# A change to a kernel

A Trainium2 kernel in Tile. Each change is traced through the code before it is run; then its result is given, and at the end why.

## The inputs

From the reference program:

~~~python
D_MODEL = 1024
BATCH = 1
SEQ = 2048
DEPTH = 1
CONV_CH = D_MODEL // 4
CONV_GROUPS = 4
CONV_WIDTH = 31
RET_VDIM = 64
RET_KDIM = RET_VDIM // 2
RET_HEADS = (3 * D_MODEL // 8) // RET_VDIM
RET_CHUNK = 128
ATT_HDIM = 64
ATT_HEADS = (3 * D_MODEL // 8) // ATT_HDIM
DILATED_BRANCHES = ((128, 1), (512, 4), (2048, 16))
ATT_BLOCK = 128
N_BUCKETS = 32
MAX_DISTANCE = 2048
D_FF = 4 * D_MODEL
EPS = 1e-6
ROPE_BASE = 10000.0
NEG_INF = -1e30
RET_W = RET_HEADS * RET_VDIM
ATT_W = ATT_HEADS * ATT_HDIM
MIX_W = CONV_CH + RET_W + ATT_W
IN_SIZES = (2 * CONV_CH, RET_HEADS * RET_KDIM, RET_HEADS * RET_KDIM, RET_W, RET_W, ATT_W, ATT_W, ATT_W)
IN_W = sum(IN_SIZES)
IN_SPLITS = [sum(IN_SIZES[:i + 1]) for i in range(len(IN_SIZES) - 1)]
kernel_name = "hybrid_conv_retention_dilated_attn"
F32 = jnp.float32
_drawn_inputs = setup_inputs
def setup_inputs(seed: int = 0) -> dict:
    key = jax.random.key(seed)
    ks = jax.random.split(key, 15)
    nrm = lambda k, shape: jax.random.normal(k, shape, F32)
    return {
        "x": nrm(ks[0], (BATCH, SEQ, D_MODEL)),
        "norm1_g": 1.0 + 0.02 * nrm(ks[1], (DEPTH, D_MODEL)),
        "w_in": nrm(ks[2], (DEPTH, D_MODEL, IN_W)) * D_MODEL ** -0.5,
        "conv_w": nrm(ks[3], (DEPTH, CONV_WIDTH, CONV_CH)) * CONV_WIDTH ** -0.5,
        "conv_b": 0.02 * nrm(ks[4], (DEPTH, CONV_CH)),
        "conv_g": 1.0 + 0.02 * nrm(ks[5], (DEPTH, CONV_CH)),
        "ret_g": 1.0 + 0.02 * nrm(ks[6], (DEPTH, RET_W)),
        "q_g": 1.0 + 0.02 * nrm(ks[7], (DEPTH, ATT_HDIM)),
        "k_g": 1.0 + 0.02 * nrm(ks[8], (DEPTH, ATT_HDIM)),
        "w_out": nrm(ks[9], (DEPTH, MIX_W, D_MODEL)) * MIX_W ** -0.5,
        "norm2_g": 1.0 + 0.02 * nrm(ks[10], (DEPTH, D_MODEL)),
        "w_ff1": nrm(ks[11], (DEPTH, D_MODEL, D_FF)) * D_MODEL ** -0.5,
        "w_ff2": nrm(ks[12], (DEPTH, D_FF, D_MODEL)) * D_FF ** -0.5,
        "rel_bias": 0.1 * nrm(ks[13], (N_BUCKETS, ATT_HEADS)),
    }
def setup_inputs(seed=0):
    import zlib
    import numpy as np
    out = dict(_drawn_inputs(seed))
    spreads = {}
    factors = {'norm1_g': 3.174,
     'conv_b': 19.315,
     'conv_g': 60.84,
     'ret_g': 7.328,
     'q_g': 8.0,
     'k_g': 8.0,
     'norm2_g': 10.65,
     'rel_bias': 23.417}
    for name, (base, spread) in spreads.items():
        noise = np.random.default_rng([zlib.crc32(name.encode()), seed]).standard_normal(out[name].shape)
        drawn = base * np.exp(spread * noise) if base else spread * noise
        out[name] = __import__('jax').numpy.asarray(drawn.astype(out[name].dtype))
    for name, factor in factors.items():
        out[name] = (out[name] * factor).astype(out[name].dtype)
    return out
~~~

## The kernel

This version passes the check below. Parts that the changes do not touch are left out, as marked.

~~~python
import math
from contextlib import ExitStack
import numpy as np
import concourse.bass as bass
from concourse import mybir
from concourse._compat import with_exitstack
F32 = mybir.dt.float32
F32R = mybir.dt.float32r
I32 = mybir.dt.int32
AF = mybir.ActivationFunctionType
ALU = mybir.AluOpType
AX = mybir.AxisListType
PSUM = bass.MemoryType.PSUM
DRAM = bass.MemoryType.DRAM
P = 128
D = 1024
KT = D // P
S = 2048
NT = S // P
FF = 4096
NF = FF // P
CONV = 256
TAPS = 31
HEADS = 6
W3 = 384
EPS = 1e-6
DILS = (1, 4, 16)
BIG = 1e30
TW = 384
HALF = 1024
GRP = 2
CH = 512
@with_exitstack
def kernel_body(ctx, tc, x, xT, w_in, g1, g2, conv_w, conv_b, conv_g, ret_g, qk_g,
                             w_out, w_ff1, w_ff2, rel_bias, ident_c, bands_c, rope_c, decay_c,
                             causal_c, groups_c, outT):
    nc = tc.nc
    const = ctx.enter_context(tc.tile_pool(name="const", bufs=1))
    small = ctx.enter_context(tc.tile_pool(name="small", bufs=4))
    dram = ctx.enter_context(tc.tile_pool(name="dram", bufs=1, space=DRAM))
    qkT_d = [dram.tile([P, 2, S], F32, name=f"qkT_d{p}") for p in range(3)]
    v_d = dram.tile([S, W3], F32, name="v_d")
    o_d = [[dram.tile([S, 132], F32, name=f"o_d{b}_{p}") for p in range(3)] for b in range(3)]
    mix_d = [[dram.tile([P, HALF], F32, name=f"mix_d{k}_{h}") for h in range(2)] for k in range(KT)]
    band_d = dram.tile([HEADS * 3, P * TW], F32, name="band_d")
    def load_const(src, shape, name):
        t = const.tile(shape, F32, name=name)
        nc.sync.dma_start(out=t[:], in_=src)
        return t
    ident = load_const(ident_c, [P, P], "ident")
    ones = const.tile([P, 1], F32, name="ones")
    nc.vector.memset(ones[:], 1.0)
    g1t = load_const(g1, [P, KT], "g1t")
    rstd = const.tile([P, NT], F32, name="rstd")
    rhalf = const.tile([P, NT], F32, name="rhalf")
    def rsqrt(y, x, n):
        b = small.tile([P, n], I32, tag=f"nb{n}", name="nb")
        t = small.tile([P, n], F32, tag=f"nt{n}", name="nt")
        nc.vector.tensor_scalar(out=b[:], in0=x.bitcast(I32), scalar1=1, scalar2=None,
                                op0=ALU.logical_shift_right)
        nc.vector.tensor_scalar(out=y.bitcast(I32), in0=b[:], scalar1=-1, scalar2=0x5F3759DF,
                                op0=ALU.mult, op1=ALU.add)
        for _ in range(3):
            nc.vector.tensor_tensor(out=t[:], in0=y, in1=x, op=ALU.mult)
            nc.vector.scalar_tensor_tensor(out=t[:], in0=t[:], scalar=-0.5, in1=y,
                                           op0=ALU.mult, op1=ALU.mult)
            nc.vector.scalar_tensor_tensor(out=y, in0=t[:], scalar=1.5, in1=y,
                                           op0=ALU.add, op1=ALU.mult)
    def bc(ap, shape, axis):
        return ap.unsqueeze(axis).to_broadcast(shape)
    psA = ctx.enter_context(tc.tile_pool(name="psA", bufs=2, space=PSUM))
    mixers = ExitStack()
    consA = mixers.enter_context(tc.tile_pool(name="consA", bufs=1))
    hp = mixers.enter_context(tc.tile_pool(name="hp", bufs=6))
    xp = mixers.enter_context(tc.tile_pool(name="xp", bufs=2))
    wp = mixers.enter_context(tc.tile_pool(name="wp", bufs=48))
    wsp = mixers.enter_context(tc.tile_pool(name="wsp", bufs=6))
    def load_a(src, shape, name):
        t = consA.tile(shape, F32, name=name)
        nc.sync.dma_start(out=t[:], in_=src)
        return t
    def split_weights(c0, n, pool, tag, stage):
        hi, lo = [], []
        for k in range(KT):
            a = pool.tile([P, n], F32R, tag=tag, name=f"whi{c0}_{k}")
            b = pool.tile([P, n], F32R, tag=tag, name=f"wlo{c0}_{k}")
            raw = stage.tile([P, n], F32, tag="raw" + tag, name=f"wraw{c0}_{k}")
            nc.sync.dma_start(out=raw[:], in_=w_in[k * P:(k + 1) * P, c0:c0 + n])
            nc.scalar.activation(out=a[:], in_=raw[:], func=AF.Copy, scale=g1t[:, k:k + 1])
            nc.vector.scalar_tensor_tensor(out=b[:], in0=raw[:], scalar=g1t[:, k:k + 1],
                                           in1=a[:].bitcast(F32), op0=ALU.mult, op1=ALU.subtract)
            hi.append(a)
            lo.append(b)
        return hi, lo
    xsrc = xT.rearrange("(k p) t -> p k t", p=P)
    def load_x(i):
        xs = xp.tile([P, KT, P], F32, tag="xs", name="xs")
        nc.sync.dma_start(out=xs[:], in_=xsrc[:, :, P * i:P * (i + 1)])
        return xs
    def load_xn(i):
        xn = cvp.tile([P, D], F32, tag="xn", name="xn")
        nc.sync.dma_start(out=xn[:], in_=x[i * P:(i + 1) * P, :])
        return xn
    def split_x(xs):
        hh = hp.tile([P, KT, P], F32R, tag="h", name="hh")
        hl = hp.tile([P, KT, P], F32R, tag="h", name="hl")
        nc.scalar.activation(out=hh[:], in_=xs[:], func=AF.Copy)
        nc.vector.tensor_tensor(out=hl[:], in0=xs[:], in1=hh[:].bitcast(F32), op=ALU.subtract)
        return hh, hl
    def gemm(ps, hs, ws):
        hh, hl = hs
        wh, wl = ws
        for k in range(KT):
            for m, (a, b) in enumerate(((hh, wh), (hh, wl), (hl, wh))):
                nc.tensor.matmul(ps, a[:, k, :], b[k][:], start=(k == 0 and m == 0), stop=(k == KT - 1 and m == 2))
    first = ExitStack()
    cvw = first.enter_context(tc.tile_pool(name="cvw", bufs=16))
    cvs = first.enter_context(tc.tile_pool(name="cvs", bufs=4))
    qkp = first.enter_context(tc.tile_pool(name="qkp", bufs=2))
    conv = ExitStack()
    cvp = conv.enter_context(tc.tile_pool(name="cvp", bufs=2, side="right"))
    cv1 = conv.enter_context(tc.tile_pool(name="cv1", bufs=1, side="right"))
    def bias_bands():
        rb = cv1.tile([33, HEADS], F32, name="rb")
        nc.vector.memset(rb[:], 1.0)
        nc.sync.dma_start(out=rb[0:32, :], in_=rel_bias)
        for b in range(3):
            bands = qkp.tile([33, TW], F32, tag="raw", name="bands", bufs=4)
            nc.sync.dma_start(out=bands[:], in_=bands_c[:, b, :])
            for h in range(HEADS):
                pb = psA.tile([P, 512], F32, tag="pt", name="pb")
                nc.tensor.matmul(pb[:, :TW], rb[:, h:h + 1].to_broadcast([33, P]), bands[:],
                                 start=True, stop=True)
                bt = qkp.tile([P, TW], F32, tag="raw", name="bt", bufs=4)
                nc.scalar.activation(out=bt[:], in_=pb[:, :TW], func=AF.Copy)
                nc.sync.dma_start(out=band_d[h * 3 + b].rearrange("(q w) -> q w", w=TW), in_=bt[:])
    x_first = [load_x(0)]
    w_conv = split_weights(0, 2 * CONV, cvw, "cw", cvs)
    xn_first = [load_xn(0)]
    x_first.append(load_x(1))
    xn_first.append(load_xn(1))
    w_att = [split_weights(1664 + g * W3, W3, wp, "w", wsp) for g in range(3)]
    bias_bands()
    cwt = cv1.tile([P, 2, TAPS], F32, name="cwt")
    nc.sync.dma_start(out=cwt[:], in_=conv_w)
    cbt = cv1.tile([P, 2], F32, name="cbt")
    nc.sync.dma_start(out=cbt[:], in_=conv_b)
    cgh = cv1.tile([P, 2], F32, name="cgh")
    nc.sync.dma_start(out=cgh[:], in_=conv_g)
    nc.vector.tensor_scalar(out=cgh[:], in0=cgh[:], scalar1=0.5, scalar2=None, op0=ALU.mult)
    grp = cv1.tile([P, 2], F32, name="grp")
    nc.sync.dma_start(out=grp[:], in_=groups_c[:, 0:2])
    cbufs = []
    gq = cv1.tile([P, 64], F32, name="gq")
    gk = cv1.tile([P, 64], F32, name="gk")
    nc.sync.dma_start(out=gk[:], in_=qk_g[1])
    nc.sync.dma_start(out=gq[:], in_=qk_g[0])
    nc.vector.scalar_tensor_tensor(out=gq[:], in0=gq[:], scalar=-0.125, in1=gk[:],
                                   op0=ALU.mult, op1=ALU.mult)
    def conv_chunk(c):
        cbuf = cbufs[c]
        accs = [cvp.tile([P, CH], F32, tag=f"acc{j}", name=f"acc{j}", bufs=1) for j in range(2)]
        for w in range(TAPS):
            for j in range(2):
                src = cbuf[:, j, w:w + CH]
                if w == 0:
                    nc.vector.tensor_scalar(out=accs[j][:], in0=src, scalar1=cwt[:, j, 0:1],
                                            scalar2=cbt[:, j:j + 1], op0=ALU.mult, op1=ALU.add)
                else:
                    nc.vector.scalar_tensor_tensor(out=accs[j][:], in0=src, scalar=cwt[:, j, w:w + 1],
                                                   in1=accs[j][:], op0=ALU.mult, op1=ALU.add)
            if w % 3 == 2:
                yield
        pm = psA.tile([P, 512], F32, tag="o", name="pm")
        for j in range(2):
            sq = cvp.tile([P, CH], F32, tag="sqc", name="sqc", bufs=1)
            nc.scalar.activation(out=sq[:], in_=accs[j][:], func=AF.Square)
            for q in range(4):
                nc.tensor.matmul(pm[:, (j * 4 + q) * 2:(j * 4 + q) * 2 + 2], sq[:, q * P:(q + 1) * P],
                                 grp[:], start=True, stop=True)
        ms = small.tile([P, 16], F32, tag="msc", name="msc")
        nc.vector.tensor_scalar(out=ms[:], in0=pm[:, 0:16], scalar1=EPS, scalar2=None, op0=ALU.add)
        rc = small.tile([P, 16], F32, tag="rc", name="rc")
        rsqrt(rc[:], ms[:], 16)
        yield
        for j in range(2):
            pr = psA.tile([P, 512], F32, tag="pt", name="pr")
            for q in range(4):
                for g in range(2):
                    cc = (j * 4 + q) * 2 + g
                    nc.tensor.matmul(pr[g * 64:(g + 1) * 64, q * P:(q + 1) * P],
                                     rc[:, cc:cc + 1].to_broadcast([P, 64]), ident[:],
                                     start=True, stop=True)
            hn = accs[j]
            nc.vector.scalar_tensor_tensor(out=hn[:], in0=accs[j][:], scalar=cgh[:, j:j + 1], in1=pr[:],
                                           op0=ALU.mult, op1=ALU.mult)
            th = cvp.tile([P, CH], F32, tag="thc", name="thc", bufs=1)
            nc.scalar.activation(out=th[:], in_=hn[:], func=AF.Tanh)
            nc.vector.scalar_tensor_tensor(out=th[:], in0=th[:], scalar=1.0, in1=hn[:],
                                           op0=ALU.add, op1=ALU.mult)
            nc.sync.dma_start(out=mix_d[j][c // 2][:, (c % 2) * CH:(c % 2 + 1) * CH], in_=th[:])
        yield
    def conv_part(i):
        xs = x_first[i] if i < 2 else load_x(i)
        hs = split_x(xs)
        xn = xn_first[i] if i < 2 else load_xn(i)
        ms = small.tile([P, 1], F32, tag="ms1", name="ms")
        nc.scalar.activation(out=xn[:], in_=xn[:], func=AF.Square, accum_out=ms[:])
        nc.vector.tensor_scalar(out=ms[:], in0=ms[:], scalar1=1.0 / D, scalar2=EPS, op0=ALU.mult, op1=ALU.add)
        rsqrt(rstd[:, i:i + 1], ms[:], 1)
        nc.vector.tensor_scalar(out=rhalf[:, i:i + 1], in0=rstd[:, i:i + 1], scalar1=0.5, scalar2=None,
                                op0=ALU.mult)
        ps = psA.tile([P, 512], F32, tag="mm", name="ps")
        gemm(ps[:], hs, w_conv)
        aa = cvp.tile([P, CONV], F32, tag="aa", name="aa")
        nc.scalar.activation(out=aa[:], in_=ps[:, 0:CONV], func=AF.Copy, scale=rhalf[:, i:i + 1])
        th = cvp.tile([P, CONV], F32, tag="th", name="th")
        nc.scalar.activation(out=th[:], in_=ps[:, CONV:2 * CONV], func=AF.Tanh, scale=rhalf[:, i:i + 1])
        nc.vector.scalar_tensor_tensor(out=aa[:], in0=th[:], scalar=1.0, in1=aa[:],
                                       op0=ALU.add, op1=ALU.mult)
        pt = psA.tile([P, 512], F32, tag="pt", name="ptc")
        for j in range(2):
            nc.tensor.transpose(pt[:, j * P:(j + 1) * P], aa[:, j * P:(j + 1) * P], ident[:])
        if i % 4 == 0:
            cbuf = cvp.tile([P, 2, TAPS - 1 + CH], F32, tag="cbuf", name="cbuf")
            if i == 0:
                nc.vector.memset(cbuf[:, :, 0:TAPS - 1], 0.0)
            else:
                nc.gpsimd.tensor_copy(out=cbuf[:, :, 0:TAPS - 1], in_=cbufs[-1][:, :, CH:CH + TAPS - 1])
            cbufs.append(cbuf)
        t0 = TAPS - 1 + (i % 4) * P
        nc.scalar.activation(out=cbufs[-1][:, :, t0:t0 + P],
                             in_=pt[:, 0:2 * P].rearrange("p (j t) -> p j t", j=2), func=AF.Copy)
        return hs
    def att_part(i, hs):
        qk = []
        ss = small.tile([P, 2 * HEADS], F32, tag="ssq", name="ssq")
        for s in range(2):
            ps = psA.tile([P, 512], F32, tag="mm", name="ps")
            gemm(ps[:, :W3], hs, w_att[s])
            raw = qkp.tile([P, W3], F32, tag="raw", name="raw", bufs=4)
            nc.scalar.activation(out=raw[:], in_=ps[:, :W3], func=AF.Copy, scale=rstd[:, i:i + 1])
            sq = qkp.tile([P, W3], F32, tag="sqq", name="sqq")
            nc.scalar.activation(out=sq[:], in_=raw[:], func=AF.Square)
            nc.vector.tensor_reduce(out=ss[:, s * HEADS:(s + 1) * HEADS],
                                    in_=sq[:].rearrange("p (h d) -> p h d", h=HEADS), axis=AX.X, op=ALU.add)
            qk.append(raw)
            yield
        ps = psA.tile([P, 512], F32, tag="mm", name="ps")
        gemm(ps[:, :W3], hs, w_att[2])
        vt = qkp.tile([P, W3], F32, tag="vt", name="vt")
        nc.scalar.activation(out=vt[:], in_=ps[:, :W3], func=AF.Copy, scale=rstd[:, i:i + 1])
        nc.sync.dma_start(out=v_d[i * P:(i + 1) * P, :], in_=vt[:])
        ms = small.tile([P, 12], F32, tag="ms12", name="ms12")
        nc.vector.tensor_scalar(out=ms[:], in0=ss[:], scalar1=1.0 / 64, scalar2=EPS,
                                op0=ALU.mult, op1=ALU.add)
        rq = small.tile([P, 12], F32, tag="rq", name="rq")
        rsqrt(rq[:], ms[:], 12)
        for s in range(2):
            v3 = qk[s][:].rearrange("p (h d) -> p h d", h=HEADS)
            nc.vector.tensor_tensor(out=v3, in0=v3, in1=bc(rq[:, s * HEADS:(s + 1) * HEADS], [P, HEADS, 64], 2),
                                    op=ALU.mult)
            if s == 0:
                nc.vector.tensor_tensor(out=v3, in0=v3, in1=bc(gq[:], [P, HEADS, 64], 1), op=ALU.mult)
            pt = psA.tile([P, 512], F32, tag="pt", name="ptq")
            for p in range(3):
                nc.tensor.transpose(pt[:, p * P:(p + 1) * P], qk[s][:, p * P:(p + 1) * P], ident[:])
            tt = qkp.tile([P, 3, P], F32, tag="tt", name="tt")
            nc.scalar.activation(out=tt[:], in_=pt[:, :W3].rearrange("p (a t) -> p a t", a=3), func=AF.Copy)
            for p in range(3):
                nc.sync.dma_start(out=qkT_d[p][:, s, i * P:(i + 1) * P], in_=tt[:, p, :])
        yield
    conv_work = []
    def some_conv(n):
        while n and conv_work:
            if next(conv_work[0], "end") == "end":
                conv_work.pop(0)
            else:
                n -= 1
    LEAD = 1
    hq = {}
    for i in range(NT + LEAD):
        if i < NT:
            hq[i] = conv_part(i)
        if i >= LEAD:
            for _ in att_part(i - LEAD, hq.pop(i - LEAD)):
                some_conv(1)
        if i % 4 == 3:
            conv_work.append(conv_chunk(i // 4))
    w_ret = [split_weights(512 + g * W3, W3, wp, "w", wsp) for g in range(3)]
    first.close()
    ret = ExitStack()
    rp = ret.enter_context(tc.tile_pool(name="rp", bufs=2, reuse_waits="tile"))
    decay = load_a(decay_c, [P, 4, HEADS], "decay")
    causal = load_a(causal_c, [P, P], "causal")
    blocks4 = load_a(groups_c[:, 2:6], [P, 4], "blocks4")
    retg = load_a(ret_g, [P, W3], "retg")
    st8 = consA.tile([P, 2, 64], F32, name="st8")
    nc.vector.memset(st8[:], 0.0)
    def retain(i):
        hs = split_x(load_x(i))
        rs = rstd[:, i:i + 1]
        rt = rp.tile([P, 2, 2, 32], F32, tag="rt", name="rt")
        nc.sync.dma_start(out=rt[:], in_=rope_c[i * P:(i + 1) * P])
        ps = psA.tile([P, 512], F32, tag="mm", name="ps")
        gemm(ps[:, :W3], hs, w_ret[0])
        raw = rp.tile([P, W3], F32, tag="raw", name="rraw", bufs=1)
        nc.scalar.activation(out=raw[:], in_=ps[:, :W3], func=AF.Copy, scale=rs)
        qk = rp.tile([P, W3], F32, tag="rqk", name="rqk")
        tmp = rp.tile([P, W3], F32, tag="rtmp", name="rtmp")
        r4 = raw[:].rearrange("p (s h d) -> p s h d", s=2, h=HEADS)
        q4 = qk[:].rearrange("p (s h d) -> p s h d", s=2, h=HEADS)
        t4 = tmp[:].rearrange("p (s h d) -> p s h d", s=2, h=HEADS)
        nc.vector.tensor_tensor(out=q4, in0=r4, in1=bc(rt[:, 0], [P, 2, HEADS, 32], 2), op=ALU.mult)
        for s in range(2):
            for e in range(2):
                nc.vector.tensor_tensor(out=t4[:, s, :, e::2], in0=r4[:, s, :, 1 - e::2],
                                        in1=bc(rt[:, 1, s, e::2], [P, HEADS, 16], 1), op=ALU.mult)
        nc.vector.tensor_tensor(out=qk[:], in0=qk[:], in1=tmp[:], op=ALU.add)
        yield
        ps = psA.tile([P, 512], F32, tag="mm", name="ps")
        gemm(ps[:, :W3], hs, w_ret[1])
        vv = rp.tile([P, W3], F32, tag="rv", name="rv")
# ... lines 324 to 327 left out
        ps = psA.tile([P, 512], F32, tag="mm", name="ps")
        gemm(ps[:, :W3], hs, w_ret[2])
        sg = rp.tile([P, W3], F32, tag="rg", name="rg")
        th = rp.tile([P, W3], F32, tag="rtmp", name="rth")
        nc.scalar.activation(out=sg[:], in_=ps[:, :W3], func=AF.Copy, scale=rhalf[:, i:i + 1])
        nc.scalar.activation(out=th[:], in_=ps[:, :W3], func=AF.Tanh, scale=rhalf[:, i:i + 1])
        nc.vector.scalar_tensor_tensor(out=sg[:], in0=th[:], scalar=1.0, in1=sg[:], op0=ALU.add, op1=ALU.mult)
        nc.gpsimd.tensor_tensor(out=sg[:], in0=sg[:], in1=retg[:], op=ALU.mult)
        yield
        pt = psA.tile([P, 512], F32, tag="pt", name="ptr")
        for s in range(2):
            nc.tensor.transpose(pt[:, s * P:(s + 1) * P], qk[:, s * 192:s * 192 + P], ident[:])
            nc.tensor.transpose(pt[0:64, (2 + s) * P:(3 + s) * P], qk[:, s * 192 + P:s * 192 + 192], ident[:])
        kT = rp.tile([P, 2, P], F32, tag="rkT", name="rkT")
        nc.scalar.activation(out=kT[:, 0, :], in_=pt[:, P:2 * P], func=AF.Copy)
        nc.scalar.activation(out=kT[0:64, 1, :], in_=pt[0:64, 3 * P:4 * P], func=AF.Copy)
        qm = rp.tile([P, HEADS, P], F32, tag="rqm", name="rqm", bufs=1)
# ... lines 345 to 348 left out
        sm = rp.tile([P, HEADS, P], F32, tag="rsm", name="rsm", bufs=1)
        for a, (h0, h1, n) in enumerate(((0, 4, P), (4, 6, 64))):
            sp = psA.tile([P, 512], F32, tag="s", name="rsp")
            w = (h1 - h0) * P
            nc.tensor.matmul(sp[:, :w], kT[0:n, a, :], qm[0:n, h0:h1, :], start=True, stop=True)
            nc.vector.tensor_tensor(out=sm[:, h0:h1, :], in0=sp[:, :w].rearrange("p (a t) -> p a t", t=P),
                                    in1=bc(causal[:], [P, h1 - h0, P], 1), op=ALU.mult)
        yield
        po = psA.tile([P, 512], F32, tag="o", name="rpo")
        for h in range(HEADS):
            a = h // 4
            n = 64 if a else P
            nc.tensor.matmul(po[:, h * 64:(h + 1) * 64], sm[:, h, :], vv[:, h * 64:(h + 1) * 64],
                             start=True, stop=(i == 0))
            if i > 0:
                nc.tensor.matmul(po[:, h * 64:(h + 1) * 64], qm[0:n, h, :], st8[0:n, a, :], start=False, stop=True)
        if i < NT - 1:
            pk = psA.tile([P, 512], F32, tag="o", name="rpk")
            for h in range(HEADS):
                r = slice(32 * (h % 4), 32 * (h % 4) + 32)
                a = h // 4
                nc.tensor.matmul(pk[r, a * 64:(a + 1) * 64], qk[:, 192 + 32 * h:192 + 32 * h + 32],
                                 vv[:, h * 64:(h + 1) * 64], start=True, stop=True)
            for a in range(2):
                n = P if a == 0 else 64
                nc.vector.tensor_tensor(out=st8[0:n, a, :], in0=st8[0:n, a, :], in1=pk[0:n, a * 64:(a + 1) * 64],
                                        op=ALU.add)
                nc.vector.tensor_scalar(out=st8[0:n, a, :], in0=st8[0:n, a, :], scalar1=decay[0:n, 3, a:a + 1],
                                        scalar2=None, op0=ALU.mult)
        sq = rp.tile([P, W3], F32, tag="rtmp", name="rsq")
        nc.scalar.activation(out=sq[:], in_=po[:, :W3], func=AF.Square)
        ss = small.tile([P, HEADS], F32, tag="rss", name="rss")
        nc.vector.tensor_reduce(out=ss[:], in_=sq[:].rearrange("p (h d) -> p h d", h=HEADS), axis=AX.X, op=ALU.add)
        nc.vector.tensor_tensor(out=ss[:], in0=ss[:], in1=decay[:, 2], op=ALU.mult)
        nc.vector.tensor_scalar(out=ss[:], in0=ss[:], scalar1=EPS, scalar2=None, op0=ALU.add)
        rr = small.tile([P, HEADS], F32, tag="rrr", name="rrr")
        rsqrt(rr[:], ss[:], HEADS)
        nc.vector.tensor_tensor(out=rr[:], in0=rr[:], in1=decay[:, 1], op=ALU.mult)
        ro = rp.tile([P, W3], F32, tag="ro", name="ro", bufs=1)
        nc.vector.tensor_tensor(out=ro[:].rearrange("p (h d) -> p h d", h=HEADS),
                                in0=po[:, :W3].rearrange("p (h d) -> p h d", h=HEADS),
                                in1=bc(rr[:], [P, HEADS, 64], 2), op=ALU.mult)
        nc.gpsimd.tensor_tensor(out=ro[:], in0=ro[:], in1=sg[:], op=ALU.mult)
        pt = psA.tile([P, 512], F32, tag="pt", name="ptr2")
        for p in range(3):
            nc.tensor.transpose(pt[:, p * P:(p + 1) * P], ro[:, p * P:(p + 1) * P], ident[:])
        rm = rp.tile([P, 3, P], F32, tag="rm", name="rm")
        nc.scalar.activation(out=rm[:], in_=pt[:, :W3].rearrange("p (a t) -> p a t", a=3), func=AF.Copy)
        t0 = (i % 8) * P
        for p in range(3):
            nc.sync.dma_start(out=mix_d[2 + p][i // 8][:, t0:t0 + P], in_=rm[:, p, :])
        yield
    for i in range(2):
        for _ in retain(i):
            some_conv(2)
    some_conv(100)
    conv.close()
    att = ExitStack()
    lp = att.enter_context(tc.tile_pool(name="lp", bufs=3, side="right", reuse_waits="tile"))
    op = att.enter_context(tc.tile_pool(name="op", bufs=3, side="right", reuse_waits="tile"))
    cp = att.enter_context(tc.tile_pool(name="cp", bufs=2, side="right", reuse_waits="tile"))
    qp = att.enter_context(tc.tile_pool(name="qp", bufs=6, side="right", reuse_waits="tile"))
    vp = att.enter_context(tc.tile_pool(name="vp", bufs=4, side="right", reuse_waits="tile"))
    evac = [0]
    def attend(big, tab, blocks, odst):
        orow = op.tile([P, 2, 132], F32, tag="orow", name="orow")
        pts = [psA.tile([P, 512], F32, tag="pt", name="pt") for _ in blocks]
        w = tab.shape[2]
        for h in range(2):
            r = slice(64 * h, 64 * h + 64)
            sp = psA.tile([P, 512], F32, tag="s", name="sp")
            for u, (qsl, ksl, vlist) in enumerate(blocks):
                n = len(vlist) * P
                nc.tensor.matmul(sp[:, u * 256:u * 256 + n], big[0][r, qsl], big[1][r, ksl], start=True, stop=True)
            for u, (qsl, ksl, vlist) in enumerate(blocks):
                nk = len(vlist)
                n = nk * P
                lt = lp.tile([P, 256], F32, tag="lt", name="lt", bufs=8)
                nc.vector.tensor_tensor_reduce(out=lt[:, :n], in0=sp[:, u * 256:u * 256 + n], in1=tab[:, h, w - n:w],
                                               scale=1.0, scalar=3.0e38, op0=ALU.add, op1=ALU.min,
                                               accum_out=orow[:, u, 128 + h:129 + h])
                nc.scalar.activation(out=lt[:, :n], in_=lt[:, :n], func=AF.Exp, scale=-1.0,
                                     bias=orow[:, u, 128 + h:129 + h], accum_out=orow[:, u, 130 + h:131 + h])
                for c in range(nk):
                    nc.tensor.transpose(pts[u][:, (h * nk + c) * P:(h * nk + c + 1) * P], lt[:, c * P:(c + 1) * P],
                                        ident[:])
        po = psA.tile([P, 512], F32, tag="o", name="po")
        for u, (qsl, ksl, vlist) in enumerate(blocks):
            nk = len(vlist)
            st = lp.tile([P, 512], F32, tag="st", name="st")
            n = 2 * nk * P
# ... lines 440 to 444 left out
            for h in range(2):
                for c in range(nk):
                    nc.tensor.matmul(po[:, u * P + h * 64:u * P + (h + 1) * 64],
                                     st[:, (h * nk + c) * P:(h * nk + c + 1) * P],
                                     vlist[c][:, h * 64:(h + 1) * 64], start=(c == 0), stop=(c == nk - 1))
        nc.scalar.activation(out=orow[:, :, 0:P], in_=po[:, 0:2 * P].rearrange("p (u c) -> p u c", u=2), func=AF.Copy)
        nc.sync.dma_start(out=odst, in_=orow[:])
    def band_table(p, b, full):
        w = 2 * P if full else P
        t = cp.tile([P, 2, w], F32, tag="tab", name="tab", bufs=3)
        for h in range(2):
            src = band_d[(2 * p + h) * 3 + b][127:127 + P * (TW - 1)].rearrange("(q w) -> q w", w=TW - 1)
            nc.sync.dma_start(out=t[:, h, :], in_=src[:, 2 * P - w:2 * P])
        return t
    def attention_all():
        late = []
        def later():
            if late and late[0][0] <= 0:
                combine(*late.pop(0)[1:])
                return True
            for x in late:
                x[0] -= 1
            return False
        for p in range(3):
            pc = slice(p * P, (p + 1) * P)
            big = []
            for s in range(2):
                t = qp.tile([P, S], F32, tag=f"qk{s}", name=f"qkt{s}", bufs=1)
                nc.sync.dma_start(out=t[:], in_=qkT_d[p][:, s, :])
                big.append(t)
            tab16 = band_table(p, 2, False)
            tab4 = band_table(p, 1, True)
# ... lines 477 to 483 left out
            for r0 in range(0, 16, 2):
                if r0 % 4 == 0:
                    vt = vp.tile([P, 4, P], F32, tag="v", name="v16")
                    nc.sync.dma_start(out=vt[:], in_=v16[:, r0:r0 + 4, :])
                blocks = []
                for r in (r0, r0 + 1):
                    sl = slice(r, r + 16 * P - 15, 16)
                    blocks.append((sl, sl, [vt[:, r % 4, :]]))
                attend(big, tab16, blocks, o16[:, r0:r0 + 2, :])
                yield
                if later():
                    yield
            for half in range(2):
                for r in range(4):
                    m0 = 2 * half
                    lo0 = max(m0 - 1, 0)
                    vt = vp.tile([P, 4, P], F32, tag="v", name="v4")
                    nc.sync.dma_start(out=vt[:, :m0 + 2 - lo0, :], in_=v4[r][:, lo0:m0 + 2, :])
                    blocks = []
                    for m in (m0, m0 + 1):
                        lo = max(m - 1, 0)
                        q0 = 512 * m + r
                        blocks.append((slice(q0, q0 + 4 * P - 3, 4), slice(512 * lo + r, q0 + 4 * P - 3, 4),
                                       [vt[:, mm - lo0, :] for mm in range(lo, m + 1)]))
                    attend(big, tab4, blocks, o4[r][:, m0:m0 + 2, :])
                    yield
                    if later():
                        yield
                prev = None
                for n in range(8 * half, 8 * half + 8, 2):
                    n0 = max(n - 1, 0)
                    vt = vp.tile([P, 4, P], F32, tag="v", name="v1")
                    nc.sync.dma_start(out=vt[:, :n + 2 - n0, :], in_=v1[:, n0:n + 2, :])
                    blocks = []
                    for nn in (n, n + 1):
                        lo = max(nn - 1, 0)
                        blocks.append((slice(nn * P, (nn + 1) * P), slice(lo * P, (nn + 1) * P),
                                       [vt[:, m - n0, :] for m in range(lo, nn + 1)]))
                    attend(big, tab1, blocks, o1[:, n:n + 2, :])
                    if n % 4 == 2:
                        late.append([2, p, n // 4])
                    yield
                    if later():
# ... lines 527 to 531 left out
    def combine(p, g):
        pt = psA.tile([P, 512], F32, tag="pt", name="ptm")
        for u in range(2):
            ot = cp.tile([P, 2, 3, 132], F32, tag="ot", name="ot")
            t0 = g * 512 + u * 256
            for b in range(3):
                nc.sync.dma_start(out=ot[:, :, b, :],
                                  in_=o_d[b][p][t0:t0 + 256, :].rearrange("(n k) c -> k n c", k=P))
            nm = ot[:, :, :, 128:130]
            sv = ot[:, :, :, 130:132]
            mn = small.tile([P, 2, 2], F32, tag="mn", name="mn")
            nc.vector.tensor_tensor(out=mn[:], in0=nm[:, :, 0, :], in1=nm[:, :, 1, :], op=ALU.min)
            nc.vector.tensor_tensor(out=mn[:], in0=mn[:], in1=nm[:, :, 2, :], op=ALU.min)
            e = small.tile([P, 2, 3, 2], F32, tag="e", name="e")
# ... lines 546 to 548 left out
            se = small.tile([P, 2, 3, 2], F32, tag="se", name="se")
            for n in range(2):
                nc.vector.tensor_tensor(out=se[:, n], in0=e[:, n], in1=sv[:, n], op=ALU.mult)
            den = small.tile([P, 2, 2], F32, tag="den", name="den")
            nc.vector.tensor_tensor(out=den[:], in0=se[:, :, 0, :], in1=se[:, :, 1, :], op=ALU.add)
            nc.vector.tensor_tensor(out=den[:], in0=den[:], in1=se[:, :, 2, :], op=ALU.add)
            nc.vector.reciprocal(out=den[:], in_=den[:])
            for b in range(3):
                nc.vector.tensor_tensor(out=e[:, :, b, :], in0=e[:, :, b, :], in1=den[:], op=ALU.mult)
            mt = cp.tile([P, 2, P], F32, tag="mt", name="mt")
            for n in range(2):
                ov = ot[:, n, :, 0:P].rearrange("p b (h d) -> p b h d", h=2)
                nc.vector.tensor_tensor(out=ov, in0=ov, in1=bc(e[:, n], [P, 3, 2, 64], 3), op=ALU.mult)
                nc.gpsimd.tensor_tensor(out=mt[:, n, :], in0=ot[:, n, 0, 0:P], in1=ot[:, n, 1, 0:P], op=ALU.add)
                nc.gpsimd.tensor_tensor(out=mt[:, n, :], in0=mt[:, n, :], in1=ot[:, n, 2, 0:P], op=ALU.add)
                nc.tensor.transpose(pt[:, (u * 2 + n) * P:(u * 2 + n + 1) * P], mt[:, n, :], ident[:])
        mo = cp.tile([P, 512], F32, tag="mo", name="mo", bufs=1)
        nc.scalar.activation(out=mo[:], in_=pt[:], func=AF.Copy)
# ... lines 567 to 570 left out
        for _ in retain(i):
# ... lines 572 to 575 left out
    for _ in heads:
# ... lines 577 to 580 left out
    constC = ctx.enter_context(tc.tile_pool(name="constC", bufs=1, reuse_waits="tile"))
    ap_ = ctx.enter_context(tc.tile_pool(name="actp", bufs=17, reuse_waits="tile"))
    stp = ctx.enter_context(tc.tile_pool(name="stp", bufs=3, reuse_waits="tile"))
    wcp = ctx.enter_context(tc.tile_pool(name="wcp", bufs=10, reuse_waits="tile"))
    x1p = ctx.enter_context(tc.tile_pool(name="x1p", bufs=8, reuse_waits="tile"))
    tp = ctx.enter_context(tc.tile_pool(name="tp", bufs=2, reuse_waits="tile"))
    hidp = ctx.enter_context(tc.tile_pool(name="hidp", bufs=8, reuse_waits="tile"))
    turn = [0]
    def bank(name):
        turn[0] += 1
        return psA.tile([P, CH], F32, tag=("mm", "s", "pt", "o")[turn[0] % 4], name=name)
    g2t = constC.tile([P, KT], F32, name="g2t")
    nc.sync.dma_start(out=g2t[:], in_=g2)
    def split(src, pool, tag, shape):
        a = pool.tile(shape, F32R, tag=tag, name="hi_" + tag)
        b = pool.tile(shape, F32R, tag=tag, name="lo_" + tag)
        raw = stp.tile(shape, F32, tag="stage", name="stage")
        nc.sync.dma_start(out=raw[:], in_=src)
        nc.scalar.activation(out=a[:], in_=raw[:], func=AF.Copy)
        nc.vector.tensor_tensor(out=b[:], in0=raw[:], in1=a[:].bitcast(F32), op=ALU.subtract)
        return a, b
    def mm3(ps, w, wsel, act, csel, first, last):
        for m, (a, b) in enumerate(((0, 0), (0, 1), (1, 0))):
            nc.tensor.matmul(ps, w[a][wsel], act[b][csel], start=(first and m == 0), stop=(last and m == 2))
    for H in range(2):
        mix = [split(mix_d[k][H][:], ap_, "act", [P, HALF]) for k in range(KT)]
        x1 = []
        ssum = [tp.tile([P, CH], F32, tag="ssum", name=f"ssum{c}") for c in range(2)]
        for d in range(KT):
            wo = split(w_out[d], wcp, "w", [P, KT, P])
            xt = x1p.tile([P, HALF], F32, tag="x1", name=f"x1_{d}")
            nc.sync.dma_start(out=xt[:], in_=xT[d * P:(d + 1) * P, H * HALF:(H + 1) * HALF])
            for c in range(2):
# ... lines 614 to 620 left out
                else:
                    sq = tp.tile([P, CH], F32, tag="sq", name="sq2")
# ... lines 623 to 625 left out
        h2 = [(ap_.tile([P, HALF], F32R, tag="act", name=f"h2h{k}"), ap_.tile([P, HALF], F32R, tag="act", name=f"h2l{k}"))
              for k in range(KT)]
        for c in range(2):
# ... lines 629 to 632 left out
            ms = small.tile([P, 4], F32, tag="ms4", name="ms4")
            nc.vector.tensor_scalar(out=ms[:], in0=pm[:, 0:4], scalar1=1.0 / D, scalar2=EPS,
                                    op0=ALU.mult, op1=ALU.add)
            r2 = small.tile([P, 4], F32, tag="r2", name="r2")
# ... lines 637 to 641 left out
            for k in range(KT):
                hf = tp.tile([P, CH], F32, tag="r", name="hf")
# ... lines 644 to 648 left out
        def ff1(g):
            hid, w2 = [], []
            for f in range(g * GRP, (g + 1) * GRP):
                w1 = split(w_ff1[f], wcp, "w", [P, KT, P])
                hh = hidp.tile([P, HALF], F32R, tag="hid", name="hidh")
                hl = hidp.tile([P, HALF], F32R, tag="hid", name="hidl")
                for c in range(2):
# ... lines 656 to 659 left out
                    r = tp.tile([P, CH], F32, tag="r", name="r")
# ... lines 661 to 667 left out
        def ff2(g, hid, w2):
            for d in range(KT):
                for c in range(2):
                    cs = slice(c * CH, (c + 1) * CH)
                    ps = bank("pso")
                    for u in range(GRP):
                        mm3(ps[:], w2[u], (slice(None), slice(d * P, (d + 1) * P)), hid[u], (slice(None), cs),
                            u == 0, u == GRP - 1)
                    nc.vector.tensor_tensor(out=x1[d][:, cs], in0=x1[d][:, cs], in1=ps[:], op=ALU.add)
                if g == NF // GRP - 1:
                    nc.sync.dma_start(out=outT[d * P:(d + 1) * P, H * HALF:(H + 1) * HALF], in_=x1[d][:])
# ... lines 679 to 739 left out
def kernel(**inputs):
# ... lines 741 to 745 left out
    args = [nc.dram_tensor(n, v.shape, mybir.dt.from_np(v.dtype), kind="ExternalInput").ap()
            for n, v in arrays.items()]
    out = nc.dram_tensor("outT", (D, S), F32, kind="ExternalOutput").ap()
# ... lines 749 to 753 left out
~~~

## The check

Each version is built for the chip and then run in the instruction-level simulator with its race detector on. The run must end, and the outputs must be finite and agree with the reference within bounds. A version can fail by a data race, a semaphore race, a deadlock, NaN or inf, wrong values, a read of memory that it has not written, or a refusal by the build. The simulator fills memory that was never written with NaN and refuses most reads of bytes that still belong to an earlier tile. Tile gives a tile its slot at its first write; tiles of one tag take their slots in the order in which the code first writes them, while other ready work may be reordered; a deadlock over slots is found when the kernel is built. The race detector takes semaphore waits and drains, with what follows from them, as order. Queue order serves between TensorE's matmuls and transposes, except in the row-tile case below; on another engine it does not order a compute instruction's write after an earlier compute instruction's read, whatever the distance. It also counts as data races, when nothing orders them, two engines on one PSUM bank and 32-partition quadrant, reads included; two matmuls from different row tiles of one tiling mode into one bank and quadrant; and two Pool instructions in which different Q7 cores both read or both write the same 16 partitions, the cores being counted from each operand's start partition. A wait on an engine's compute instruction covers its earlier compute instructions. Most reads of SBUF or PSUM bytes last written under another tensor's name are refused, padding included.

## Change 1, to the kernel above

~~~diff
--- before.py
+++ after.py
@@ -29,6 +29,7 @@
 TW = 384
 HALF = 1024
 GRP = 2
+CHUNKS = {0: 4, 4: 4, 8: 4, 12: 2, 14: 2}
 CH = 512
 @with_exitstack
 def kernel_body(ctx, tc, x, xT, w_in, g1, g2, conv_w, conv_b, conv_g, ret_g, qk_g,
@@ -71,10 +72,7 @@
     psA = ctx.enter_context(tc.tile_pool(name="psA", bufs=2, space=PSUM))
     mixers = ExitStack()
     consA = mixers.enter_context(tc.tile_pool(name="consA", bufs=1))
-    hp = mixers.enter_context(tc.tile_pool(name="hp", bufs=6))
-    xp = mixers.enter_context(tc.tile_pool(name="xp", bufs=2))
     wp = mixers.enter_context(tc.tile_pool(name="wp", bufs=48))
-    wsp = mixers.enter_context(tc.tile_pool(name="wsp", bufs=6))
     def load_a(src, shape, name):
         t = consA.tile(shape, F32, name=name)
         nc.sync.dma_start(out=t[:], in_=src)
@@ -84,7 +82,7 @@
         for k in range(KT):
             a = pool.tile([P, n], F32R, tag=tag, name=f"whi{c0}_{k}")
             b = pool.tile([P, n], F32R, tag=tag, name=f"wlo{c0}_{k}")
-            raw = stage.tile([P, n], F32, tag="raw" + tag, name=f"wraw{c0}_{k}")
+            raw = stage.tile([P, n], F32, tag="raw", name=f"wraw{c0}_{k}")
             nc.sync.dma_start(out=raw[:], in_=w_in[k * P:(k + 1) * P, c0:c0 + n])
             nc.scalar.activation(out=a[:], in_=raw[:], func=AF.Copy, scale=g1t[:, k:k + 1])
             nc.vector.scalar_tensor_tensor(out=b[:], in0=raw[:], scalar=g1t[:, k:k + 1],
@@ -94,7 +92,7 @@
         return hi, lo
     xsrc = xT.rearrange("(k p) t -> p k t", p=P)
     def load_x(i):
-        xs = xp.tile([P, KT, P], F32, tag="xs", name="xs")
+        xs = hx["x"].tile([P, KT, P], F32, tag="xs", name="xs")
         nc.sync.dma_start(out=xs[:], in_=xsrc[:, :, P * i:P * (i + 1)])
         return xs
     def load_xn(i):
@@ -102,8 +100,8 @@
         nc.sync.dma_start(out=xn[:], in_=x[i * P:(i + 1) * P, :])
         return xn
     def split_x(xs):
-        hh = hp.tile([P, KT, P], F32R, tag="h", name="hh")
-        hl = hp.tile([P, KT, P], F32R, tag="h", name="hl")
+        hh = hx["h"].tile([P, KT, P], F32R, tag="h", name="hh")
+        hl = hx["h"].tile([P, KT, P], F32R, tag="h", name="hl")
         nc.scalar.activation(out=hh[:], in_=xs[:], func=AF.Copy)
         nc.vector.tensor_tensor(out=hl[:], in0=xs[:], in1=hh[:].bitcast(F32), op=ALU.subtract)
         return hh, hl
@@ -114,8 +112,10 @@
             for m, (a, b) in enumerate(((hh, wh), (hh, wl), (hl, wh))):
                 nc.tensor.matmul(ps, a[:, k, :], b[k][:], start=(k == 0 and m == 0), stop=(k == KT - 1 and m == 2))
     first = ExitStack()
+    wsp = first.enter_context(tc.tile_pool(name="wsp", bufs=6))
+    hx = {"h": first.enter_context(tc.tile_pool(name="hp", bufs=8)),
+          "x": first.enter_context(tc.tile_pool(name="xp", bufs=2))}
     cvw = first.enter_context(tc.tile_pool(name="cvw", bufs=16))
-    cvs = first.enter_context(tc.tile_pool(name="cvs", bufs=4))
     qkp = first.enter_context(tc.tile_pool(name="qkp", bufs=2))
     conv = ExitStack()
     cvp = conv.enter_context(tc.tile_pool(name="cvp", bufs=2, side="right"))
@@ -135,7 +135,7 @@
                 nc.scalar.activation(out=bt[:], in_=pb[:, :TW], func=AF.Copy)
                 nc.sync.dma_start(out=band_d[h * 3 + b].rearrange("(q w) -> q w", w=TW), in_=bt[:])
     x_first = [load_x(0)]
-    w_conv = split_weights(0, 2 * CONV, cvw, "cw", cvs)
+    w_conv = split_weights(0, 2 * CONV, cvw, "cw", wsp)
     xn_first = [load_xn(0)]
     x_first.append(load_x(1))
     xn_first.append(load_xn(1))
@@ -158,47 +158,48 @@
     nc.vector.scalar_tensor_tensor(out=gq[:], in0=gq[:], scalar=-0.125, in1=gk[:],
                                    op0=ALU.mult, op1=ALU.mult)
     def conv_chunk(c):
-        cbuf = cbufs[c]
-        accs = [cvp.tile([P, CH], F32, tag=f"acc{j}", name=f"acc{j}", bufs=1) for j in range(2)]
+        tile0, nt, cbuf = cbufs[c]
+        w_ = nt * P
+        accs = [cvp.tile([P, CH], F32, tag=f"acc{j}", name=f"acc{j}", bufs=1)[:, :w_] for j in range(2)]
         for w in range(TAPS):
             for j in range(2):
-                src = cbuf[:, j, w:w + CH]
+                src = cbuf[:, j, w:w + w_]
                 if w == 0:
-                    nc.vector.tensor_scalar(out=accs[j][:], in0=src, scalar1=cwt[:, j, 0:1],
+                    nc.vector.tensor_scalar(out=accs[j], in0=src, scalar1=cwt[:, j, 0:1],
                                             scalar2=cbt[:, j:j + 1], op0=ALU.mult, op1=ALU.add)
                 else:
-                    nc.vector.scalar_tensor_tensor(out=accs[j][:], in0=src, scalar=cwt[:, j, w:w + 1],
-                                                   in1=accs[j][:], op0=ALU.mult, op1=ALU.add)
+                    nc.vector.scalar_tensor_tensor(out=accs[j], in0=src, scalar=cwt[:, j, w:w + 1],
+                                                   in1=accs[j], op0=ALU.mult, op1=ALU.add)
             if w % 3 == 2:
                 yield
         pm = psA.tile([P, 512], F32, tag="o", name="pm")
         for j in range(2):
-            sq = cvp.tile([P, CH], F32, tag="sqc", name="sqc", bufs=1)
-            nc.scalar.activation(out=sq[:], in_=accs[j][:], func=AF.Square)
-            for q in range(4):
-                nc.tensor.matmul(pm[:, (j * 4 + q) * 2:(j * 4 + q) * 2 + 2], sq[:, q * P:(q + 1) * P],
+            sq = cvp.tile([P, CH], F32, tag="tc", name="sqc", bufs=1)[:, :w_]
+            nc.scalar.activation(out=sq, in_=accs[j], func=AF.Square)
+            for q in range(nt):
+                nc.tensor.matmul(pm[:, (j * nt + q) * 2:(j * nt + q) * 2 + 2], sq[:, q * P:(q + 1) * P],
                                  grp[:], start=True, stop=True)
-        ms = small.tile([P, 16], F32, tag="msc", name="msc")
-        nc.vector.tensor_scalar(out=ms[:], in0=pm[:, 0:16], scalar1=EPS, scalar2=None, op0=ALU.add)
-        rc = small.tile([P, 16], F32, tag="rc", name="rc")
-        rsqrt(rc[:], ms[:], 16)
+        ms = small.tile([P, 4 * nt], F32, tag=f"msc{nt}", name="msc", bufs=2)
+        nc.vector.tensor_scalar(out=ms[:], in0=pm[:, 0:4 * nt], scalar1=EPS, scalar2=None, op0=ALU.add)
+        rc = small.tile([P, 4 * nt], F32, tag=f"rc{nt}", name="rc", bufs=2)
+        rsqrt(rc[:], ms[:], 4 * nt)
         yield
         for j in range(2):
             pr = psA.tile([P, 512], F32, tag="pt", name="pr")
-            for q in range(4):
+            for q in range(nt):
                 for g in range(2):
-                    cc = (j * 4 + q) * 2 + g
+                    cc = (j * nt + q) * 2 + g
                     nc.tensor.matmul(pr[g * 64:(g + 1) * 64, q * P:(q + 1) * P],
                                      rc[:, cc:cc + 1].to_broadcast([P, 64]), ident[:],
                                      start=True, stop=True)
             hn = accs[j]
-            nc.vector.scalar_tensor_tensor(out=hn[:], in0=accs[j][:], scalar=cgh[:, j:j + 1], in1=pr[:],
+            nc.vector.scalar_tensor_tensor(out=hn, in0=accs[j], scalar=cgh[:, j:j + 1], in1=pr[:, :w_],
                                            op0=ALU.mult, op1=ALU.mult)
-            th = cvp.tile([P, CH], F32, tag="thc", name="thc", bufs=1)
-            nc.scalar.activation(out=th[:], in_=hn[:], func=AF.Tanh)
-            nc.vector.scalar_tensor_tensor(out=th[:], in0=th[:], scalar=1.0, in1=hn[:],
+            th = cvp.tile([P, CH], F32, tag="tc", name="thc", bufs=1)[:, :w_]
+            nc.scalar.activation(out=th, in_=hn, func=AF.Tanh)
+            nc.vector.scalar_tensor_tensor(out=th, in0=th, scalar=1.0, in1=hn,
                                            op0=ALU.add, op1=ALU.mult)
-            nc.sync.dma_start(out=mix_d[j][c // 2][:, (c % 2) * CH:(c % 2 + 1) * CH], in_=th[:])
+            nc.sync.dma_start(out=mix_d[j][tile0 // 8][:, (tile0 % 8) * P:(tile0 % 8) * P + w_], in_=th)
         yield
     def conv_part(i):
         xs = x_first[i] if i < 2 else load_x(i)
@@ -221,15 +222,16 @@
         pt = psA.tile([P, 512], F32, tag="pt", name="ptc")
         for j in range(2):
             nc.tensor.transpose(pt[:, j * P:(j + 1) * P], aa[:, j * P:(j + 1) * P], ident[:])
-        if i % 4 == 0:
+        if i in CHUNKS:
             cbuf = cvp.tile([P, 2, TAPS - 1 + CH], F32, tag="cbuf", name="cbuf")
             if i == 0:
                 nc.vector.memset(cbuf[:, :, 0:TAPS - 1], 0.0)
             else:
-                nc.gpsimd.tensor_copy(out=cbuf[:, :, 0:TAPS - 1], in_=cbufs[-1][:, :, CH:CH + TAPS - 1])
-            cbufs.append(cbuf)
-        t0 = TAPS - 1 + (i % 4) * P
-        nc.scalar.activation(out=cbufs[-1][:, :, t0:t0 + P],
+                w_ = cbufs[-1][1] * P
+                nc.gpsimd.tensor_copy(out=cbuf[:, :, 0:TAPS - 1], in_=cbufs[-1][2][:, :, w_:w_ + TAPS - 1])
+            cbufs.append((i, CHUNKS[i], cbuf))
+        t0 = TAPS - 1 + (i - cbufs[-1][0]) * P
+        nc.scalar.activation(out=cbufs[-1][2][:, :, t0:t0 + P],
                              in_=pt[:, 0:2 * P].rearrange("p (j t) -> p j t", j=2), func=AF.Copy)
         return hs
     def att_part(i, hs):
@@ -277,7 +279,7 @@
                 conv_work.pop(0)
             else:
                 n -= 1
-    LEAD = 1
+    LEAD = 2
     hq = {}
     for i in range(NT + LEAD):
         if i < NT:
@@ -285,11 +287,13 @@
         if i >= LEAD:
             for _ in att_part(i - LEAD, hq.pop(i - LEAD)):
                 some_conv(1)
-        if i % 4 == 3:
-            conv_work.append(conv_chunk(i // 4))
+        if i < NT and i == cbufs[-1][0] + cbufs[-1][1] - 1:
+            conv_work.append(conv_chunk(len(cbufs) - 1))
     w_ret = [split_weights(512 + g * W3, W3, wp, "w", wsp) for g in range(3)]
     first.close()
     ret = ExitStack()
+    hx["h"] = ret.enter_context(tc.tile_pool(name="hp2", bufs=6, reuse_waits="tile"))
+    hx["x"] = ret.enter_context(tc.tile_pool(name="xp2", bufs=2, reuse_waits="tile"))
     rp = ret.enter_context(tc.tile_pool(name="rp", bufs=2, reuse_waits="tile"))
     decay = load_a(decay_c, [P, 4, HEADS], "decay")
     causal = load_a(causal_c, [P, P], "causal")
@@ -400,7 +404,7 @@
         yield
     for i in range(2):
         for _ in retain(i):
-            some_conv(2)
+            some_conv(1)
     some_conv(100)
     conv.close()
     att = ExitStack()
~~~

### Trace

**1. Hunks in order.**
- `CHUNKS = {0: 4, 4: 4, 8: 4, 12: 2, 14: 2}`: first tile and tile count of each conv chunk.
- Pools `hp`, `xp` and `wsp` leave `mixers`. They reopen in `first`, with `hp` at 8 buffers. `cvs` is gone.
- `split_weights` stages under the tag "raw". `w_conv` stages in `wsp` (n=512), which is shared with n=384.
- `load_x` and `split_x` go through the dict `hx`.
- `conv_chunk` gets width `w_ = nt * P`. `sqc` and `thc` share tag "tc" (1 buffer), and `msc{nt}`, `rc{nt}` have 2 buffers.
- `conv_part` keeps `(i, CHUNKS[i], cbuf)` in `cbufs`, with a new halo copy and new `t0`.
- `LEAD = 2`, and a new condition for appending chunks.
- After `first.close()`, `hp2` (6) and `xp2` (2) open in `ret`.
- `some_conv(1)` replaces `some_conv(2)` in the first two retains.

**2. Names and pool lifetimes.** `hx` is bound before `x_first = [load_x(0)]`, and `wsp` before `w_conv`. `w_ret` uses `wsp` ahead of `first.close()`. The next `load_x` is in `retain(0)`, after both dict entries are replaced. Could pending conv work touch a closed pool? `conv_chunk` uses `cvp`, `cv1`, `small`, `psA`, `const` and `mix_d`, none of them in `first`. The pools of `first` close with no user left in the code. `ret`'s own close lies in left-out lines. `rp` was already in `ret` and `retain` needs it to its end, so `hp2` and `xp2` live as long as `rp` does.

**3. Space.** Bytes per partition, tiles padded to 32, in the first phase:
- `const` 704; `consA` 96+512+32+1536+512 = 2688.
- `small`, from printed tags: before 1120·4 = 4480. The chunk tags fall from 512 to 384, and `nb8`, `nt8` add 256, giving 4608.
- `wp` 73728; `wsp` 6·2048 = 12288; `hp` 8·4096 = 32768; `xp` 8192; `cvw` 32768.
- `qkp` 6144+9216 = 15360.
- `cvp` 8192+4096+2048+2048+2048+8704 = 27136; `cv1` 896.

The sum is 211136 against about 208 KiB, leaving about 1,700. The earlier version sums to 209984. Left-out lines may hold another `small` tag, which would narrow the margin. On the printed lines it fits. In the second phase, 32768 for `hp2` and `xp2` plus about 27 KiB of `rp` replace over 100 KB of `first`, so that phase is looser.

**4. Staging.** The tag "raw" takes its maximum, 2048 bytes. Each `raw` is fully written by its DMA over its own `[P, n]` and then read over the same range. Six slots rotate, and the readers (activation, `scalar_tensor_tensor`) need only fresh `cvw` or `wp` tiles. `w_ret` needs 48 "w" slots; the last use of `w_att` is `att_part(15)` at i=17, earlier in the code. No cycle forms.

**5. `hp` with `LEAD = 2`.** At i=0,1 pairs 0 and 1 are written. At i=2, pair 2 is written and `att_part(0)` runs. At i=4, pair 4 takes pair 0's slots, whose last reader ran in iteration 2. At i=15, pair 15 takes pair 11's, read last at i=13. At i=16,17 only `att_part(14)` and `att_part(15)` run. Three pairs are live in four places, so there is room.

**6. Chunk appends.** i=3: 0+4-1, chunk 0. i=7: chunk 1. i=11: chunk 2. i=12: `cbufs[-1]` is (12,2), 13≠12. i=13: chunk 3. i=15: chunk 4. At i=16,17 `i < NT` stops it. Each chunk is appended once, with index `len(cbufs) - 1`.

**7. Is a `cbuf` slot needed before its old reader is written in the code?** A chunk yields 10 times in the taps, then twice: 12. `att_part` yields 3 times per i. Chunk 0 runs in i=4..7 (12 yields, done), and cbuf 2 is first written at i=8. Chunk 1 runs in i=8..11, and cbuf 3 is written at i=12. Both are fine. Chunk 2 runs from i=12 and has 6 yields by the end of i=13, that is, taps 0 to 17. At i=14 cbuf 4 wants chunk 2's slot (2 buffers), while taps 18 to 30, which read cbuf 2, come later in the code. This is the serious place.

**8. Following that place.** The first write of cbuf 4 is the `nc.gpsimd.tensor_copy`. It must wait until the taps of chunk 2 are finished. Do those taps need anything held behind cbuf 4? Tap 18 reads `cbuf[:, j, w:w + w_]`, `cwt` and `accs[j]`. The accumulators already have their slots, and cbuf 2 was completed by i=11. The taps take no PSUM and no new tile. What waits behind cbuf 4 is the activation of `conv_part(14)`, which holds one "pt" bank; `conv_part(15)`'s activation then holds another. "pt" tiles of chunk 2 (`pr`) come after all taps, so they do not guard the slot. The chain is taps 18..30, release, copy, activation, with no edge back. Slots are given at the first write and other ready work may move ahead, so the Vector taps can be placed before the copy. Step 7's worry is a stall, not a cycle. The copy's wait covers all taps of both j, so no write-after-read is left unordered.

**9. Halo and `t0`.** i=4, 8, 12: the previous nt is 4, so columns 512..541 are copied, as before. i=14: previous nt 2, `w_`=256, columns 256..285. i=13 wrote `t0`=30+128=158, up to 285, so these are written. They are the last 30 tokens of tile 13. i=14: `t0`=30; i=15: 158. Chunk 4 reads up to 30+256=286 exclusive, all written. The copy is Pool, SBUF to SBUF, starting at partition 0 on both sides.

**10. Body at nt=2.** `pm` columns `(j*2+q)*2` reach 8, and `pm[:, 0:8]` is read. `cc` has the same indexing. `pr` is written on both 64-partition halves over 0..255, and `pr[:, :w_]` is read. `ms` and `rc` are `[P, 8]`, and `rsqrt(...,8)` creates tags `nb8`, `nt8`. At nt=4 it is 16 as before. Destinations: tile0 0→half 0 col 0, 4→512, 8→half 1 col 0, 12→512 (256 wide), 14→768 (256 wide). The halves are fully covered. `accs`, `sq`, `th` are slices of tiles used as access patterns, and slicing a slice is ordinary here.

**11. Tag "tc", one slot.** First writes come in order sq0, sq1, th0, th1. sq1 waits for sq0's matmuls. th0 waits for sq1's, which precede `ms`, `rc` and `pr`. th1 waits for th0's DMA. The next chunk's sq0 waits for th1's DMA. None needs a later holder. `acc` tiles: chunk 3 starts only after chunk 2's generator is exhausted.

**12. Tail.** i=16,17 give chunk 3 six yields. Retains 0 and 1 give a few more, then `some_conv(100)` covers the at most 18 remaining, before `conv.close()`. At each printed yield in `retain` its PSUM tiles have been read already, so `pm` and `pr` find banks. Part of `retain` is left out and not judged.

**13. Space reuse by `hp2`, `xp2`.** They lie over old `wsp` and `hp`. Each new tile is fully written (DMA, activation, subtract) before it is read, and Tile waits for the old users. Those users are the `w_ret` staging reads and the last gemms, none of which depends on `retain`.

**14. Weighing.** No certain fault was found. The riskiest new access is cbuf 4's first write at i=14 onto chunk 2's slot; it is closed by the taps `scalar_tensor_tensor(out=accs[j], in0=src, ...)`, which need nothing behind it. Remaining risks are a build-time slot deadlock there if the scheduler orders less freely, and the margin of about 1,700 bytes. The forecast is a pass.

Verdict before the run: it passes the check (chance of passing: 80 in 100).

### Result

The version passed the check.

## Why change 1 passed

A near version read memory that it had not written, or went out of bounds:

~~~text
RuntimeError: Attempt to read data for psum tensor pm_4172 (id: 149) accessed memory that's potentially conflicting with
  - rpk_4126 (line 370, id: 147)
~~~

From that version to this one:

~~~diff
--- before.py
+++ after.py
@@ -178,10 +178,10 @@
             nc.scalar.activation(out=sq, in_=accs[j], func=AF.Square)
             for q in range(nt):
-                nc.tensor.matmul(pm[:, (j * 4 + q) * 2:(j * 4 + q) * 2 + 2], sq[:, q * P:(q + 1) * P],
+                nc.tensor.matmul(pm[:, (j * nt + q) * 2:(j * nt + q) * 2 + 2], sq[:, q * P:(q + 1) * P],
                                  grp[:], start=True, stop=True)
-        ms = small.tile([P, 16], F32, tag="msc", name="msc")
-        nc.vector.tensor_scalar(out=ms[:], in0=pm[:, 0:16], scalar1=EPS, scalar2=None, op0=ALU.add)
-        rc = small.tile([P, 16], F32, tag="rc", name="rc")
-        rsqrt(rc[:], ms[:], 16)
+        ms = small.tile([P, 4 * nt], F32, tag=f"msc{nt}", name="msc", bufs=2)
+        nc.vector.tensor_scalar(out=ms[:], in0=pm[:, 0:4 * nt], scalar1=EPS, scalar2=None, op0=ALU.add)
+        rc = small.tile([P, 4 * nt], F32, tag=f"rc{nt}", name="rc", bufs=2)
+        rsqrt(rc[:], ms[:], 4 * nt)
         yield
         for j in range(2):
@@ -189,5 +189,5 @@
             for q in range(nt):
                 for g in range(2):
-                    cc = (j * 4 + q) * 2 + g
+                    cc = (j * nt + q) * 2 + g
                     nc.tensor.matmul(pr[g * 64:(g + 1) * 64, q * P:(q + 1) * P],
                                      rc[:, cc:cc + 1].to_broadcast([P, 64]), ident[:],
~~~

The place that could break is the group statistic in `pm` once a chunk may hold `nt` = 2 tiles. The matmuls write two columns at `(j * nt + q) * 2`: columns 0 to 7 for `nt` = 2, 0 to 15 for `nt` = 4, with no gap. `pm[:, 0:4 * nt]` reads exactly those columns, and `cc = (j * nt + q) * 2 + g` picks from the same packed layout.

The near version kept `(j * 4 + q) * 2` with `pm[:, 0:16]`. At `nt` = 2 it wrote columns 0 to 3 and 8 to 11, and read 4 to 7 and 12 to 15 as well. `pm` shares tag "o" with `rpk`. By the yields, chunk 3 reaches `pm` only during the first retains, after a `rpk` was made, so the unwritten columns still held bytes of `rpk`. The message names that pair.

The deciding rule is the checker's, seen in the message: most reads of bytes last written under another tensor's name are refused, and this one was. In the kernel before the change all 16 columns were written, because `for q in range(4)` ran. On a chip the near version's `cc` would pick only written columns, so the stray values look unused; not run.

The `cbuf` reuse at tile 14 holds too: the remaining taps need nothing held behind the `nc.gpsimd.tensor_copy`.

The trace in hindsight. The forecast was right. Step 10 decided it: at `nt` = 2 the writes fill columns 0 to 7 and `pm[:, 0:8]` is read, which is exactly what the near version lacked; `cc` has the same indexing. It did not mention that stale bytes of another "o" tile would be refused. The recount gives the same 211136 and 209984 bytes, the same four `hp` pairs, and six yields of chunk 2 before tile 14. The pass settles the doubts in steps 3, 8 and 14: the space fits, and the slot of chunk 2's `cbuf` causes no deadlock at build. Step 12 left part of `retain` unjudged, and the placement in step 13, over old `wsp` and `hp`, was a guess that nothing depends on.

To carry over. When a fixed trip count becomes variable, recompute for the smallest count the columns written to each shared PSUM tile and the columns read, and check that the read width and the later index cover only written columns.
